# A change to a kernel

A Trainium2 kernel in raw Bass. Each change is traced through the code before it is run; then its result is given, and at the end why.

## The inputs

From the reference program:

~~~python
D_MODEL = 1024
BATCH = 1
SEQ = 1024
DEPTH = 2
DEC_BATCH = 8
DEC_SEQ = 8
PAST_LEN = 4096
PAGE_SIZE = 128
F32 = jnp.float32
EPS = 1e-6
N_EVEN = (DEPTH + 1) // 2
N_ODD = DEPTH // 2
GLA_HEADS = 4
GLA_DK = 64
GLA_DV = 128
GLA_RANK = 16
GLA_TAU = 16.0
GLA_CHUNK = 64
GLA_QK = GLA_HEADS * GLA_DK
GLA_VW = GLA_HEADS * GLA_DV
MLA_HEADS = 8
MLA_NOPE = 64
MLA_ROPE = 32
MLA_V = 64
MLA_QK = MLA_NOPE + MLA_ROPE
MLA_VW = MLA_HEADS * MLA_V
Q_LORA = 384
KV_LORA = 256
ROPE_THETA = 10000.0
Q_BLOCK = 128
EVEN_SPLITS = (GLA_QK, GLA_QK, GLA_VW, GLA_VW, GLA_RANK, Q_LORA, KV_LORA, MLA_ROPE, MLA_VW)
EVEN_IN = sum(EVEN_SPLITS)
EVEN_MIX = GLA_VW + MLA_VW
D_RNN = 1280
RNN_BLOCKS = 10
RNN_BW = D_RNN // RNN_BLOCKS
CONV_W = 4
LRU_C = 8.0
kernel_name = 'hybrid_gla_mla_rglru_step'
~~~

The reference program's inputs, by name, type and shape:

~~~text
x_prompt: float32 [1, 1024, 1024]
x_sample: float32 [8, 8, 1024]
state_gla: float32 [1, 8, 4, 64, 128]
cache_ckv: float32 [1, 320, 128, 256]
cache_kr: float32 [1, 320, 128, 32]
state_rglru_h: float32 [1, 8, 1280]
state_rglru_conv: float32 [1, 8, 3, 1280]
page_table: int32 [8, 32]
ln_even: float32 [1, 1024]
w_in_even: float32 [1, 1024, 2736]
gla_w_f2: float32 [1, 16, 256]
gla_b_f: float32 [1, 256]
gla_out_norm: float32 [1, 128]
mla_q_norm: float32 [1, 384]
mla_kv_norm: float32 [1, 256]
mla_w_uq: float32 [1, 384, 768]
mla_w_ukv: float32 [1, 256, 1024]
mla_qh_norm: float32 [1, 96]
mla_kh_norm: float32 [1, 96]
w_out_even: float32 [1, 1024, 1024]
ln_odd: float32 [1, 1024]
w_in_odd: float32 [1, 1024, 2560]
conv_w: float32 [1, 4, 1280]
conv_b: float32 [1, 1280]
rg_w_a: float32 [1, 10, 128, 128]
rg_b_a: float32 [1, 1280]
rg_w_x: float32 [1, 10, 128, 128]
rg_b_x: float32 [1, 1280]
rg_lambda: float32 [1, 1280]
w_out_odd: float32 [1, 1280, 1024]
~~~

## The kernel

This version passes the check below. Parts that the changes do not touch are left out, as marked.

~~~python
from contextlib import ExitStack
import numpy as np
import concourse.bass as bass
from concourse import mybir
F32 = mybir.dt.float32
F32R = mybir.dt.float32r
I32 = mybir.dt.int32
ALU = mybir.AluOpType
ACT = mybir.ActivationFunctionType
X = mybir.AxisListType.X
EPS = 1e-6
P = 128
DM = 1024
KC = DM // P
SEQ = 1024
NB, NT = 8, 8
NS = NB * NT
TOK = SEQ + NS
PT = SEQ // P
TILES = PT + 1
HG, DK, DV, RANK = 4, 64, 128, 16
# ... lines 22 to 24 left out
HM, NOPE, ROPE, VD = 8, 64, 32, 64
QKD = NOPE + ROPE
QL, KVL = 384, 256
QW = HG * DK
VW = HG * DV
KVROW = KVL + ROPE
# ... lines 31 to 35 left out
PAST, PAGE = 4096, 128
NPG = PAST // PAGE
GP = 4
# ... lines 39 to 46 left out
def rows(t):
    return P if t < PT else NS
def cols(t):
    return slice(t * P, t * P + rows(t))
def over(ap, axis, n):
    a = ap.unsqueeze(axis)
    shape = list(a.shape)
    shape[axis] = n
    return a.broadcast_to(shape)
class Steps:
    def __init__(self, sem):
        self.sem, self.n = sem, 0
# ... lines 59 to 64 left out
        self.nc, self.ctx, self.made = nc, ctx, 0
        self.dve_steps = Steps(self.sem("dve_steps"))
        self.act_steps = Steps(self.sem("act_steps"))
        self.pool_steps = Steps(self.sem("pool_steps"))
    def inverse_root(self, pool, x):
        return pool.tensor_tensor(x, x, self.mhalf[0:x.shape[0], :].broadcast_to(list(x.shape)), ALU.pow)
    def sem(self, name):
        self.made += 1
        return self.ctx.enter_context(self.nc.semaphore(name))
    def sb(self, ctx, name, shape, dt=F32):
        return ctx.enter_context(self.nc.sbuf_tensor(name, shape, dt))
    def ps(self, ctx, name, shape):
        return ctx.enter_context(self.nc.psum_tensor(name, shape, F32))
# ... lines 78 to 81 left out
    def table(name, shape, rows_of=False):
        t = c.sb(c.ctx, name, shape)
        dst = t[:, :, :] if len(shape) == 3 else t[:, :]
        todo.append((dst, d[name].partition_broadcast(P) if rows_of else d[name]))
        return t
    c.ident = table("ident", [P, P])
    c.rot = table("rot", [P, TILES, 2 * ROPE])
    c.out_norm = table("out_norm", [P, DV], True)
    c.q_norm = table("q_norm", [P, QL], True)
    c.kv_norm = table("kv_norm", [P, KVL], True)
    c.qh_norm = table("qh_norm", [P, QKD], True)
    c.kh_norm = table("kh_norm", [P, QKD], True)
# ... lines 94 to 96 left out
    c.gq = c.sb(c.ctx, "gq", [P, QKD])
    c.ones = c.sb(c.ctx, "ones", [P, P])
    c.mhalf = c.sb(c.ctx, "mhalf", [P, 1])
    c.qs_tok = c.sb(c.ctx, "qs_tok", [NS, HM, QKD])
    c.cks = c.sb(c.ctx, "cks", [NS, KVL + 1])
    c.krs = c.sb(c.ctx, "krs", [NS, ROPE])
    c.rks = c.sb(c.ctx, "rks", [NS, HM])
    with nc.Block() as block:
        @block.sync
        def _(sp):
            for dst, src in todo:
                sp.dma_start(dst, src).then_inc(loaded, 16)
            sp.wait_ge(loaded, 16 * len(todo))
        @block.vector
        def _(dve):
            step = c.dve_steps
            dve.wait_ge(loaded, 16 * len(todo))
            step(dve, dve.memset(c.ones[:, :], 1.0))
            step(dve, dve.memset(c.mhalf[:, :], -0.5))
            step(dve, dve.memset(c.cks[:, :], 1.0))
            step(dve, dve.tensor_tensor(c.gq[:, 0:NOPE], c.qh_norm[:, 0:NOPE], c.kh_norm[:, 0:NOPE], ALU.mult))
            step(dve, dve.tensor_copy(c.gq[:, NOPE:], c.qh_norm[:, NOPE:]))
            step(dve, dve.tensor_scalar(c.gq[:, :], c.gq[:, :], QKD ** -0.5, None, ALU.mult))
def norm_transpose(c, tag, src, gain, xT):
    nc = c.nc
    with ExitStack() as ctx:
# ... lines 123 to 126 left out
        ms = c.sb(ctx, tag + "ms", [P, TILES])
        ri = c.sb(ctx, tag + "ri", [P, TILES])
        pt = [c.ps(ctx, f"{tag}pt{i}", [P, KC, P]) for i in range(2)]
        x_in = [c.sem(f"{tag}x_in{i}") for i in range(NX)]
        squares = c.sem(tag + "squares")
# ... lines 132 to 135 left out
        with nc.Block() as block:
            @block.sync
            def _(sp):
                for t in range(TILES):
                    if t >= NX:
                        sp.wait_ge(normed, t - NX + 1)
                    sp.dma_start(xs[0:rows(t), t % NX, :], src(t)).then_inc(x_in[t % NX], 16)
            @block.scalar
            def _(act):
                def square(t):
                    act.wait_ge(x_in[t % NX], 16 * (t // NX + 1))
                    act.activation(sq[0:rows(t), :], xs[0:rows(t), t % NX, :], ACT.Square, scale=DM ** -0.5,
                                   accum_out=ms[0:rows(t), t:t + 1]).then_inc(squares, 1)
                square(0)
                for t in range(TILES):
# ... lines 151 to 156 left out
                    act.activation(xn[0:rows(t), t % 2, :], xs[0:rows(t), t % NX, :], ACT.Copy,
                                   scale=ri[0:rows(t), t:t + 1]).then_inc(normed, 1)
            @block.vector
            def _(dve):
                for t in range(TILES):
                    dve.wait_ge(turned, t + 1)
                    dve.tensor_tensor(xT[:, :, cols(t)], pt[t % 2][:, :, 0:rows(t)],
                                      over(gain[:, :], 2, rows(t)), ALU.mult).then_inc(gained, 1)
            @block.gpsimd
            def _(pool):
                for t in range(TILES):
                    pool.wait_ge(squares, t + 1)
                    c.pool_steps(pool, pool.tensor_scalar(ri[0:rows(t), t:t + 1], ms[0:rows(t), t:t + 1], EPS, None, ALU.add))
                    c.inverse_root(pool, ri[0:rows(t), t:t + 1]).then_inc(roots, 1)
            @block.tensor
            def _(pe):
                for t in range(TILES):
                    pe.wait_ge(normed, t + 1)
                    if t >= 2:
                        pe.wait_ge(gained, t - 1)
                    for k in range(KC):
                        mm = pe.transpose(pt[t % 2][:, k, 0:rows(t)], xn[0:rows(t), t % 2, k * P:(k + 1) * P],
                                          c.ident[0:rows(t), 0:rows(t)])
                    mm.then_inc(turned, 1)
def project_even(c, d, big, cqk, ga, gla_in):
    nc = c.nc
    v, qk, fa = gla_in
    with ExitStack() as ctx:
# ... lines 185 to 189 left out
        w_in = [c.sem("even_w_in0"), c.sem("even_w_in1")]
# ... lines 191 to 199 left out
        with nc.Block() as block:
            @block.sync
            def _(sp):
# ... lines 203 to 215 left out
                sp.wait_ge(gb_out[1], 16 * (TILES // 2))
            @block.tensor
            def _(pe):
                for u, (b, i) in enumerate(units):
# ... lines 220 to 222 left out
                    if b in (0, "fa"):
                        if b == 0:
                            pe.wait_ge(w_in[0], 16)
# ... lines 226 to 233 left out
                    else:
                        pe.wait_ge(w_in[b % 2], 16 * (b // 2 + 1))
# ... lines 236 to 240 left out
                    if (b == 0 and i == 3) or (b not in (0, "fa") and i == TILES - 1):
                        pe.wait_ge(made, u + 1)
                        pe.sem_inc(w_used, 1)
            @block.scalar
            def _(act):
                for u, (b, i) in enumerate(units):
                    act.wait_ge(made, u + 1)
                    z = pz[u % 2]
                    if b in (0, "fa"):
                        m = P if b == 0 else RANK
                        dst = qk[:, i, :] if b == 0 else fa[:, :]
                        scale = DK ** -0.5 if b == 0 and i < 2 else 1.0
                        act.activation(dst, z[0:m, :, :].rearrange("p a n -> p (a n)")[:, 0:TOK], ACT.Copy,
                                       scale=scale).then_inc(kept, 1)
                        continue
                    r = rows(i)
                    if b == 1:
                        dst = v[0:r, i, :]
                    elif b == 2:
                        dst = ga[0:r, i, :]
                    elif b == 3:
                        dst = cqk[0:r, i, 0:QL]
                    elif b == 4:
                        dst = cqk[0:r, i, QL:]
                    else:
                        dst = gbs[0:r, i % 2, :]
# ... lines 267 to 270 left out
def gla_decay(c, d, qk, fa, qm, km, et):
    nc = c.nc
    with ExitStack() as ctx:
# ... lines 274 to 284 left out
        with nc.Block() as block:
            @block.sync
            def _(sp):
                sp.dma_start(wf2[:, :], d["gla_w_f2"]).then_inc(decay_in, 16)
                sp.dma_start(resets[:, :], d["resets"].partition_broadcast(P)).then_inc(decay_in, 16)
            @block.tensor
            def _(pe):
                pe.wait_ge(decay_in, 32)
                for i in range(2):
                    for j, (t0, n) in enumerate(NSPLIT):
                        mm = pe.matmul(pf[i][:, j, 0:n], wf2[:, i * P:(i + 1) * P], fa[:, t0:t0 + n],
                                       start=True, stop=True)
                    mm.then_inc(f_made, 1)
# ... lines 298 to 300 left out
            def _(act):
# ... lines 302 to 308 left out
                act.activation(e[:, :, :], e[:, :, :], ACT.Exp, scale=1 / TAU).then_inc(exped, 1)
                act.wait_ge(arg, 2)
                act.activation(e[:, :, :], e[:, :, :], ACT.Exp, scale=-1 / TAU).then_inc(exped, 1)
                act.wait_ge(arg, 3)
                act.activation(e[:, :, :], g[:, :, :], ACT.Exp, scale=1 / TAU).then_inc(exped, 1)
                act.wait_ge(arg, 4)
                act.activation(e[:, :, :], e[:, :, :], ACT.Exp, scale=1 / TAU).then_inc(exped, 1)
# ... lines 316 to 319 left out
            def _(dve):
# ... lines 321 to 328 left out
                def differ(sign_k, at):
# ... lines 330 to 337 left out
                    dve.sem_inc(arg, 1)
# ... lines 339 to 344 left out
                dve.sem_inc(arg, 1)
                dve.wait_ge(exped, 3)
                step(dve, dve.tensor_tensor(qk[:, 0:2, :], qk[:, 0:2, :], e[:, :, :], ALU.mult))
                for i in range(2):
                    for ee, n, dst in zip(chunks(e, i), (CH, NT), (et[:, i, 0:NCH], et[:, i, NCH:])):
                        step(dve, dve.tensor_copy(dst.unsqueeze(2), ee[:, :, n - 1:n]))
# ... lines 351 to 359 stand in the diff
        a_sb = c.sb(ctx, "a_sb", [P, 2, HG, P])
        k_tok = c.sb(ctx, "k_tok", [P, 2, QW])
        S = c.sb(ctx, "S", [P, 4, 2, 2, DV])
        S0 = c.sb(ctx, "S0", [P, NB, 2, 2, DV])
        sq = c.sb(ctx, "gla_sq", [P, VW])
        o = c.sb(ctx, "gla_o", [P, 2, VW])
        r4 = c.sb(ctx, "gla_r4", [P, TILES, HG])
# ... lines 367 to 375 stand in the diff
        k_made, k_kept = c.sem("k_made"), c.sem("k_kept")
        u_made, s_made = c.sem("u_made"), c.sem("s_made")
        z_made, zk_made = c.sem("z_made"), c.sem("zk_made")
        o_made, o_squared, o_done = c.sem("o_made"), c.sem("o_squared"), c.sem("o_done")
        x_made, x_kept = c.sem("gx_made"), c.sem("gx_kept")
# ... lines 381 to 386 stand in the diff
            def _(sp):
                for dst, name in ((cm, "gla_causal"), (cms, "gla_causal_s"), (rm, "gla_rows")):
                    sp.dma_start(dst[:, :], d[name]).then_inc(gla_in, 16)
                sp.wait_ge(s_zeroed, 1)
                for i, w in enumerate(HALVES):
                    sp.dma_start(S0[w, :, :, i, :], d["state_gla"][w]).then_inc(gla_in, 16)
                sp.wait_ge(s_made, 4 * NC)
                for i, w in enumerate(HALVES):
                    sp.dma_start(d["gla_state"][w, 0], S[w, NCH % 4, :, i, :]).then_inc(state_out, 16)
                    sp.dma_start(d["gla_state"][w, 1:], S0[w, :, :, i, :]).then_inc(state_out, 16)
                sp.wait_ge(state_out, 64)
            @block.tensor
            def _(pe):
                def scores(t):
                    if t >= 1:
                        pe.wait_ge(a_kept, t)
                    for h in range(HG):
                        w = HALVES[h % 2]
# ... lines 405 to 414 stand in the diff
                    pe.wait_ge(k_kept, t + 1)
                    for par in range(2):
# ... lines 417 to 425 left out
                def turn(t):
                    pe.wait_ge(o_done, t + 1)
                    if t >= 1:
                        pe.wait_ge(x_kept, t)
                    for h in range(HG):
                        mm = pe.transpose(px[:, h, 0:rows(t)], o[0:rows(t), t % 2, h * DV:(h + 1) * DV],
                                          c.ident[0:rows(t), 0:rows(t)])
                    mm.then_inc(x_made, 1)
                scores(0)
# ... lines 435 to 443 stand in the diff
                                  start=(h == 0), stop=True, skip_group_check=True)
                    for par in range(2):
                        n = 2 * t + par
                        if n:
                            for i in range(2):
                                mm = pe.matmul(po[HALVES[par], 2 * i:2 * i + 2, :],
                                               qk[:, i, t * P + par * CH:t * P + par * CH + CH],
                                               S[:, n % 4, i, :, :], start=False, stop=True, skip_group_check=True)
                    mm.then_inc(o_made, 1)
                    if t >= 1:
# ... lines 454 to 460 stand in the diff
                        pe.matmul(po[0:NS, 2 * i:2 * i + 2, :], qz[:, i, b, :], S0[:, b, i, :, :],
                                  start=(i == 0 and b == 0), stop=True, skip_group_check=True)
                for h in range(HG):
                    mm = pe.matmul(po[0:NS, h, :], a_sb[0:NS, PT % 2, h, 0:NS], v[0:NS, PT, h * DV:(h + 1) * DV],
# ... lines 465 to 478 left out
            def _(pool):
                for t in range(TILES):
                    r = r4[0:rows(t), t, :]
# ... lines 482 to 494 stand in the diff
                        act.wait_ge(x_made, t)
                        act.activation(big[:, 0:4, cols(t - 1)], px[:, :, 0:P], ACT.Copy).then_inc(x_kept, 1)
                act.wait_ge(x_made, TILES)
                act.activation(big[:, 0:4, cols(PT)], px[:, :, 0:NS], ACT.Copy).then_inc(x_kept, 1)
            @block.vector
            def _(dve):
# ... lines 501 to 509 left out
                def keep(t):
# ... lines 511 to 518 left out
                    dve.scalar_tensor_tensor(out=a_sb[0:r, t % 2, 1:HG:2, 0:r], in0=pa[1][0:r, :, 0:r], scalar=3e38,
                                             in1=over(mask[0:r, :], 1, 2), op0=ALU.min, op1=ALU.mult)\
                       .then_inc(a_kept, 1)
# ... lines 522 to 528 stand in the diff
                        dve.wait_ge(s_made, 4 * n)
                    if NCH > n >= 4:
                        dve.wait_ge(o_made, (n - 4 + 1) // 2 + 1)
                    for i in range(2):
                        for hh, w in enumerate(HALVES):
# ... lines 534 to 536 left out
                            old = S[w, n % 4, i, hh, :] if n < NCH else S0[w, n - NCH, i, hh, :]
                            new = S[w, (n + 1) % 4, i, hh, :] if n < NCH else old
# ... lines 539 to 545 stand in the diff
                                                over(c.out_norm[0:r, :], 1, HG), ALU.mult))
# ... lines 547 to 612 stand in the diff
                sp.dma_start(wuq[:, :, :], d["mla_w_uq"].rearrange("(k p) n -> p k n", p=P)).then_inc(w_in, 16)
                sp.dma_start(wukv[:, :, :], d["mla_w_ukv"].rearrange("(k p) n -> p k n", p=P)).then_inc(w_in, 16)
# ... lines 615 to 748 stand in the diff
    with ExitStack() as ctx:
        causal = c.sb(ctx, "causal", [P, P])
# ... lines 751 to 756 left out
        pt = c.ps(ctx, "att_pt", [P, PT, P])
        po = [c.ps(ctx, f"att_po{i}", [P, 512]) for i in range(2)]
# ... lines 759 to 764 left out
        with nc.Block() as block:
            @block.sync
            def _(sp):
                sp.dma_start(causal[:, :], d["causal"]).then_inc(att_in, 16)
                sp.dma_start(gb[:, 0:PT, :], d["gb"][0:SEQ, :].rearrange("(t p) n -> p t n", p=P)).then_inc(att_in, 16)
# ... lines 770 to 815 left out
            def _(act):
                def keep_out(i):
                    act.wait_ge(o_turned, i + 1)
                    act.activation(big[:, 4:8, cols(i)], pt[:, 0:4, :], ACT.Copy).then_inc(o_kept, 1)
                for n, (i, h) in enumerate(units):
# ... lines 821 to 824 left out
                    act.activation(pr[:, n % 2, 0:length], s[n % 2][:, 0:length], ACT.Exp, bias=mx[:, n:n + 1],
                                   accum_out=den[:, n:n + 1]).then_inc(exped, 1)
# ... lines 827 to 830 left out
            def _(dve):
# ... lines 832 to 851 left out
                for n in range(N + 1):
                    if n + 1 < N:
                        biggest(n + 1)
                    if n < N:
# ... lines 856 to 859 left out
                        dve.tensor_copy(prT[:, n % 2, 0:i + 1, :], pt[:, 0:i + 1, :]).then_inc(t_kept, 1)
                    if n >= 1:
                        weigh(n - 1)
def page_queries(c, d, QS, wk, wkh, wkl, qh, ql, QR, M, ACC):
    nc = c.nc
    with ExitStack() as ctx:
# ... lines 866 to 880 left out
        with nc.Block() as block:
            @block.sync
            def _(sp):
                sp.dma_start(wk[:, :, :], d["mla_w_ukv"].rearrange("(k p) n -> p k n", p=P)).then_inc(q_in, 16)
                sp.dma_start(nmask[:, :], d["new_mask"]).then_inc(q_in, 16)
# ... lines 886 to 927 left out
            def _(act):
                step = c.act_steps
                act.wait_ge(pe_done, 1)
                act.activation(wkT[:, :, :], p4[0:NOPE, :, :], ACT.Copy).then_inc(act_done, 1)
                act.wait_ge(pe_done, 3)
                step(act, act.activation(ckT[:, :, :], pc[:, 0:2, :], ACT.Copy))
                act.activation(krT[:, :], pc[0:ROPE, 2, :], ACT.Copy).then_inc(act_done, 1)
                act.wait_ge(dve_done, 6)
                act.activation(sn[:, :, :], sn[:, :, :], ACT.Exp).then_inc(act_done, 1)
            @block.vector
            def _(dve):
# ... lines 939 to 950 left out
                for j in range(2):
                    src = p4[:, 4 * j:4 * j + 4, :].rearrange("p a n -> p (a n)")
# ... lines 953 to 985 left out
def paged(c, d, wkh, wkl, qh, ql, QR, M, ACC):
    nc = c.nc
    U = NPG // GP
    ROUNDS = NB
    PAGES = U * GP
    KS = 4
# ... lines 992 to 1003 left out
        krr = c.sb(ctx, "krr_p", [P, KS, GP * ROPE])
# ... lines 1005 to 1011 left out
        rk = c.sb(ctx, "rk_p", [P, 2, GP, HM])
# ... lines 1013 to 1020 left out
        pk = [c.ps(ctx, f"pg_k{i}", [P, 512]) for i in range(2)]
        psc = [c.ps(ctx, f"pg_s{i}", [P, GP, HQ]) for i in range(2)]
        pm = c.ps(ctx, "pg_m", [P, 512])
        po = c.ps(ctx, "pg_o", [P, 512])
# ... lines 1025 to 1073 left out
                    def step(ins):
                        ins.then_inc(key_steps, 1)
                        at[0] += 1
                        pool.wait_ge(key_steps, U * per * i + at[0])
# ... lines 1078 to 1280 left out
                        def step(ins):
                            ins.then_inc(loop_steps, 1)
                            at[0] += 1
                            dve.wait_ge(loop_steps, U * LOOP_STEPS * i + (s * LOOP_STEPS + at[0]))
# ... lines 1285 to 1312 left out
                def step(ins):
                    ins.then_inc(loop_steps, 1)
                    after[0] += 1
                    dve.wait_ge(loop_steps, U * LOOP_STEPS * ROUNDS + after[0])
# ... lines 1317 to 1334 left out
            def _(sp):
                sp.dma_start(gb[:, :], d["gb"][SEQ:TOK, :]).then_inc(gin, 16)
# ... lines 1337 to 1376 left out
        py = [c.ps(ctx, f"{tag}py{i}", [P, 2, 512]) for i in range(2)]
        w_in, x_in = c.sem(tag + "w_in"), [c.sem(f"{tag}x_in{i}") for i in range(2)]
# ... lines 1379 to 1396 left out
            def _(pe):
                pe.wait_ge(w_in, 16)
                for t in range(TILES):
                    if t >= 2:
                        pe.wait_ge(summed, t - 1)
                    for a in range(2):
                        for k in range(kc):
                            mm = pe.matmul(py[t % 2][0:rows(t), a, :], xT[:, k, cols(t)],
                                           wo[:, k, a * 512:(a + 1) * 512], start=(k == 0), stop=(k == kc - 1))
                    mm.then_inc(made, 1)
            @block.vector
            def _(dve):
                for t in range(TILES):
                    r = rows(t)
                    dve.wait_ge(made, t + 1)
                    dve.wait_ge(x_in[t % 2], 16 * (t // 2 + 1))
                    if t >= 2:
                        dve.wait_ge(stored[t % 2], 16 * (t // 2))
                    dve.tensor_tensor(y[0:r, t % 2, :], py[t % 2][0:r, :, :].rearrange("p a n -> p (a n)"),
                                      xs[0:r, t % 2, :], ALU.add).then_inc(summed, 1)
def rglru(c, d, big, yT):
    nc = c.nc
    HIST = CW - 1
    with ExitStack() as ctx:
# ... lines 1421 to 1446 left out
        w_in = [c.sem("rg_w_in0"), c.sem("rg_w_in1")]
# ... lines 1448 to 1454 left out
        with nc.Block() as block:
# ... lines 1456 to 1475 left out
            def _(pe):
                with pe.Fori(0, RB // 2) as i:
                    for s in range(2):
                        n = 2 * i + s
                        pe.wait_ge(w_in[s], 64 * i + 64)
# ... lines 1481 to 1495 left out
            def _(act):
# ... lines 1497 to 1499 left out
                act.activation(t1[:, :], t1[:, :], ACT.Exp, scale=-1.0).then_inc(prep, 1)
                act.wait_ge(prep, 2)
                with act.Fori(0, RB // 2) as i:
                    for s in range(2):
# ... lines 1504 to 1508 left out
                        act.activation(up[:, HIST:], flat(pz[0])[:, 0:SEQ], ACT.Copy).then_inc(u_kept, 1)
# ... lines 1510 to 1520 left out
                        act.activation(a[:, :], r[:, :], ACT.Exp, scale=sp8[:, 0, bass.ds(n, 1)]).then_inc(a_made, 1)
                        act.activation(th[:, :], r[:, :], ACT.Tanh, scale=sp8[:, 1, bass.ds(n, 1)]).then_inc(a_made, 1)
# ... lines 1523 to 1525 left out
            def _(dve):
# ... lines 1527 to 1544 left out
                dve.sem_inc(y_made, 2)
                dve.sem_inc(u_kept, 1)
                dve.sem_inc(g_kept, 1)
                dve.sem_inc(gates, 2)
                dve.sem_inc(prep, 1)
                with dve.Fori(0, RB // 2) as i:
                    for s in range(2):
# ... lines 1552 to 1583 left out
                        dve.sem_inc(b_in, 1)
# ... lines 1585 to 1601 left out
def program(nc, d):
    with ExitStack() as outer:
# ... lines 1604 to 1611 left out
        big = c.sb(outer, "big", [P, KC, TOK])
        norm_transpose(c, "n1_", x_in, c.ln_even, big)
        with ExitStack() as even:
# ... lines 1615 to 1620 stand in the diff
                    qk = c.sb(g, "qk", [P, 4, TOK])
                    fa = c.sb(g, "fa", [RANK, TOK])
                    project_even(c, d, big, cqk, ga, (v, qk, fa))
                    qm = c.sb(g, "qm", [P, 2, TOK])
# ... lines 1625 to 1635 stand in the diff
            wkh = c.sb(even, "wk_high", [P, 2, HM * NOPE], F32R)
            wkl = c.sb(even, "wk_low", [P, 2, HM * NOPE], F32R)
            qh = c.sb(even, "qabs_high", [P, 2, NB, HQ], F32R)
# ... lines 1639 to 1651 left out
def constants():
    half = ROPE // 2
    inv = (10000.0 ** (-np.arange(half, dtype=np.float64) / half)).astype(np.float32)
    def rot(pos):
# ... lines 1656 to 1658 left out
    pos = np.concatenate([np.arange(SEQ), PAST + np.arange(NS) % NT, np.zeros(P - NS)])
# ... lines 1660 to 1713 left out
    for name, shape in OUTPUTS.items():
        d[name] = nc.dram_tensor("out_" + name, shape, F32, kind="ExternalOutput").ap()
    for name, shape in SCRATCH.items():
# ... lines 1717 to 1729 left out
~~~

## The check

Each version is built for the chip and then run in the instruction-level simulator with its race detector on. The run must end, and the outputs must be finite and agree with the reference within bounds. A version can fail by a data race, a semaphore race, a deadlock, NaN or inf, wrong values, a read of memory that it has not written, or a refusal by the build. The simulator fills memory that was never written with NaN and refuses most reads of bytes that still belong to an earlier tile.

## Change 1, to the kernel above

~~~diff
--- before.py
+++ after.py
@@ -351,9 +351,10 @@
                 differ(True, "end")
                 dve.wait_ge(exped, 4)
                 step(dve, dve.tensor_tensor(qk[:, 2:4, :], qk[:, 2:4, :], e[:, :, :], ALU.mult))
-def gla(c, d, big, ga, v, qk, qm, km, et):
+def gla(c, d, big, ga, v, qk, qm, km, et, cqk, lat):
     nc = c.nc
     with ExitStack() as ctx:
+        csq = c.sb(ctx, "csq", [P, QL])
         cm = c.sb(ctx, "gla_causal", [P, P])
         cms = c.sb(ctx, "gla_causal_s", [NS, NS])
         rm = c.sb(ctx, "gla_row_mask", [NS, NB])
@@ -367,9 +368,9 @@
         qz = c.sb(ctx, "gla_qz", [P, 2, NB, NS])
         kz = c.sb(ctx, "gla_kz", [NS, NB, QW])
         pa = [c.ps(ctx, f"pa{i}", [P, 2, P]) for i in range(2)]
-        pk = [c.ps(ctx, f"pk{i}", [P, QW]) for i in range(2)]
+        pk = c.ps(ctx, "pk", [P, QW])
         pu = [c.ps(ctx, f"pu{i}", [P, 2, DV]) for i in range(2)]
-        po = c.ps(ctx, "po", [P, HG, DV])
+        pos = [c.ps(ctx, f"po{i}", [P, HG, DV]) for i in range(2)]
         px = c.ps(ctx, "px", [P, HG, P])
         gla_in = c.sem("gla_in")
         a_made, a_kept = c.sem("a_made"), c.sem("a_kept")
@@ -381,6 +382,7 @@
         state_out = c.sem("gla_state_out")
         s_zeroed = c.sem("s_zeroed")
         o_summed, o_rooted = c.sem("o_summed"), c.sem("o_rooted")
+        latents_squared = c.sem("latents_squared")
         NC = NCH + NB
         with nc.Block() as block:
             @block.sync
@@ -405,10 +407,10 @@
                         mm = pe.matmul(pa[h % 2][0:rows(t), h // 2, 0:rows(t)], km[w, h // 2, cols(t)],
                                        qm[w, h // 2, cols(t)], start=True, stop=True)
                     mm.then_inc(a_made, 1)
-                    if t >= 2:
-                        pe.wait_ge(k_kept, t - 1)
+                    if t >= 1:
+                        pe.wait_ge(k_kept, t)
                     for i in range(2):
-                        mm = pe.transpose(pk[t % 2][0:rows(t), i * P:(i + 1) * P], qk[:, 2 + i, cols(t)],
+                        mm = pe.transpose(pk[0:rows(t), i * P:(i + 1) * P], qk[:, 2 + i, cols(t)],
                                           c.ident[:, :])
                     mm.then_inc(k_made, 1)
                 def updates(t):
@@ -435,9 +437,10 @@
                 for t in range(PT):
                     scores(t + 1)
                     updates(t)
+                    po = pos[t % 2]
                     pe.wait_ge(a_kept, t + 1)
-                    if t >= 1:
-                        pe.wait_ge(o_done, t)
+                    if t >= 2:
+                        pe.wait_ge(o_done, t - 1)
                     pe.wait_ge(s_made, 4 * (2 * t + 1))
                     for h in range(HG):
                         pe.matmul(po[:, h, :], a_sb[:, t % 2, h, :], v[:, t, h * DV:(h + 1) * DV],
@@ -454,7 +457,8 @@
                         turn(t - 1)
                 pe.wait_ge(a_kept, PT + 1)
                 pe.wait_ge(z_made, 1)
-                pe.wait_ge(o_done, PT)
+                po = pos[PT % 2]
+                pe.wait_ge(o_done, PT - 1)
                 pe.wait_ge(gla_in, 80)
                 for i in range(2):
                     for b in range(NB):
@@ -482,13 +486,26 @@
                     pool.wait_ge(o_summed, t + 1)
                     c.pool_steps(pool, pool.tensor_scalar(r, r, EPS, None, ALU.add))
                     c.inverse_root(pool, r).then_inc(o_rooted, 1)
+                pool.wait_ge(latents_squared, 1)
+                c.pool_steps(pool, pool.tensor_scalar(lat[:, 0:PT, 0:2], lat[:, 0:PT, 0:2], EPS, None, ALU.add))
+                c.pool_steps(pool, pool.tensor_scalar(lat[0:NS, PT:, 0:2], lat[0:NS, PT:, 0:2], EPS, None, ALU.add))
+                for m in (lat[:, 0:PT, 0:2], lat[0:NS, PT:, 0:2]):
+                    c.pool_steps(pool, pool.tensor_tensor(m, m, over(c.mhalf[0:m.shape[0], :], 1, m.shape[1])
+                                                          .broadcast_to(list(m.shape)), ALU.pow))
             @block.scalar
             def _(act):
                 for t in range(TILES):
                     r = rows(t)
+                    for i, (a, b) in enumerate(((0, QL), (QL, QL + KVL), (QL + KVL, QL + KVROW))):
+                        n = (QL, KVL, QKD)[i]
+                        c.act_steps(act, act.activation(csq[0:r, 0:b - a], cqk[0:r, t, a:b], ACT.Square,
+                                                        scale=n ** -0.5, accum_out=lat[0:r, t, i:i + 1]))
+                    if t == PT:
+                        act.sem_inc(latents_squared, 1)
+                    po = pos[t % 2]
                     act.wait_ge(o_made, t + 1)
                     if t >= 1:
-                        act.wait_ge(o_done, t)
+                        act.wait_ge(o_summed, t)
                     act.activation(sq[0:r, :], po[0:r, :, :].rearrange("p h n -> p (h n)"), ACT.Square,
                                    scale=DV ** -0.5).then_inc(o_squared, 1)
                     if t >= 1:
@@ -522,7 +539,7 @@
                     dve.wait_ge(k_made, t + 1)
                     if t >= 2:
                         dve.wait_ge(u_made, 2 * (t - 1))
-                    dve.tensor_copy(k_tok[0:r, t % 2, :], pk[t % 2][0:r, :]).then_inc(k_kept, 1)
+                    dve.tensor_copy(k_tok[0:r, t % 2, :], pk[0:r, :]).then_inc(k_kept, 1)
                 def state(n):
                     dve.wait_ge(u_made, n + 1)
                     if n:
@@ -539,7 +556,7 @@
                             dve.scalar_tensor_tensor(out=new, in0=old, scalar=et[w, i, n:n + 1],
                                                      in1=pu[n % 2][w, i, :], op0=ALU.mult, op1=ALU.add)\
                                .then_inc(s_made, 1)
-                def finish(t):
+                def sums(t):
                     r = rows(t)
                     step(dve, dve.tensor_tensor(ga[0:r, t, :].rearrange("p (h n) -> p h n", h=HG),
                                                 ga[0:r, t, :].rearrange("p (h n) -> p h n", h=HG),
@@ -547,66 +564,69 @@
                     dve.wait_ge(o_squared, t + 1)
                     dve.tensor_reduce(r4[0:r, t, :], sq[0:r, :].rearrange("p (h n) -> p h n", h=HG), X, ALU.add)\
                        .then_inc(o_summed, 1)
+                def finish(t):
+                    r = rows(t)
                     dve.wait_ge(o_rooted, t + 1)
                     if t >= 2:
                         dve.wait_ge(x_made, t - 1)
                     ov = o[0:r, t % 2, :].rearrange("p (h n) -> p h n", h=HG)
-                    step(dve, dve.tensor_tensor(ov, po[0:r, :, :], over(r4[0:r, t, :], 2, DV), ALU.mult))
+                    step(dve, dve.tensor_tensor(ov, pos[t % 2][0:r, :, :], over(r4[0:r, t, :], 2, DV), ALU.mult))
                     dve.tensor_tensor(o[0:r, t % 2, :], o[0:r, t % 2, :], ga[0:r, t, :], ALU.mult).then_inc(o_done, 1)
                 keep(0)
                 for t in range(PT):
                     keep(t + 1)
                     state(2 * t)
                     state(2 * t + 1)
-                    finish(t)
+                    if t >= 1:
+                        finish(t - 1)
+                    sums(t)
                 dve.wait_ge(k_kept, TILES)
                 for b in range(NB):
                     last = dve.tensor_scalar(kz[:, b, :], k_tok[0:NS, PT % 2, :], rm[:, b:b + 1], None, ALU.mult)
                 last.then_inc(zk_made, 1)
+                finish(PT - 1)
+                sums(PT)
                 dve.wait_ge(o_made, TILES)
                 for b in range(NB):
                     state(NCH + b)
                 finish(PT)
-def rotate(dve, step, out, x, a, b, rot):
+def rotate(dve, step, out, x, a, b, rot, each=False):
     n, h = x.shape[1], ROPE // 2
-    step(dve, dve.tensor_tensor(a, x, over(rot[:, 0:ROPE], 1, n), ALU.mult))
-    step(dve, dve.tensor_tensor(b[:, :, 0:h], x[:, :, h:], over(rot[:, ROPE:ROPE + h], 1, n), ALU.mult))
-    step(dve, dve.tensor_tensor(b[:, :, h:], x[:, :, 0:h], over(rot[:, ROPE + h:], 1, n), ALU.mult))
+    def r(lo, hi):
+        return rot[:, :, lo:hi] if each else over(rot[:, lo:hi], 1, n)
+    step(dve, dve.tensor_tensor(a, x, r(0, ROPE), ALU.mult))
+    step(dve, dve.tensor_tensor(b[:, :, 0:h], x[:, :, h:], r(ROPE, ROPE + h), ALU.mult))
+    step(dve, dve.tensor_tensor(b[:, :, h:], x[:, :, 0:h], r(ROPE + h, 2 * ROPE), ALU.mult))
     return dve.tensor_tensor(out, a, b, ALU.add)
-def mla_heads(c, d, cqk, QT, QS, KT, VB):
+def mla_heads(c, d, cqk, lat, QT, QS, KT, VB):
     nc = c.nc
     with ExitStack() as ctx:
         wuq = c.sb(ctx, "wuq", [P, 3, HM * QKD])
         wukv = c.sb(ctx, "wukv", [P, 2, HM * (NOPE + VD)])
-        csq = c.sb(ctx, "csq", [P, QL])
-        ms = c.sb(ctx, "mla_ms", [P, 2, 3])
-        cn = c.sb(ctx, "cn", [P, QL + KVL])
-        cT = c.sb(ctx, "cT", [P, 5, P])
-        q = c.sb(ctx, "q", [P, HM, QKD])
-        k = c.sb(ctx, "k", [P, HM, QKD])
+        cT = c.sb(ctx, "cT", [P, 2, 5, P])
+        q = c.sb(ctx, "q", [P, 2, HM, QKD])
+        k = c.sb(ctx, "k", [P, 2, HM, QKD])
         sqq = c.sb(ctx, "sqq", [P, HM, QKD])
         sqk = c.sb(ctx, "sqk", [P, HM, NOPE])
-        rqk = c.sb(ctx, "rqk", [P, 2, HM])
-        rq, rk = rqk[:, 0, :], rqk[:, 1, :]
-        krr = c.sb(ctx, "krr", [P, 1, ROPE])
+        rqk = c.sb(ctx, "rqk", [P, 2, 2, HM])
+        krr = c.sb(ctx, "krr", [P, TILES, ROPE])
         ta = c.sb(ctx, "ta", [P, HM, ROPE])
         tb = c.sb(ctx, "tb", [P, HM, ROPE])
-        pt = c.ps(ctx, "mla_pt", [P, 8, P])
+        pt = c.ps(ctx, "mla_pt", [P, HM, P])
         pq = c.ps(ctx, "mla_pq", [P, 2, 512])
         pkv = c.ps(ctx, "mla_pkv", [P, 2, 512])
         ph = c.ps(ctx, "mla_ph", [P, HM, P])
         w_in = c.sem("mla_w_in")
-        squares, cn_made, cn_turned, ct_kept = (c.sem("mla_" + n) for n in ("squares", "cn_made", "cn_turned", "ct_kept"))
-        qkv_made, qkv_kept = c.sem("qkv_made"), c.sem("qkv_kept")
-        heads_made, heads_turned, heads_kept = c.sem("heads_made"), c.sem("heads_turned"), c.sem("heads_kept")
+        cn_made, cn_turned, ct_kept = (c.sem("mla_" + n) for n in ("cn_made", "cn_turned", "ct_kept"))
+        qkv_made, q_kept, kv_kept = c.sem("qkv_made"), c.sem("q_kept"), c.sem("kv_kept")
+        heads_made = c.sem("heads_made")
+        q_turned, k_turned, QT_kept, KT_kept = (c.sem("heads_" + n) for n in ("q_turned", "k_turned", "QT_kept", "KT_kept"))
         ckv_out = c.sem("ckv_out")
-        c_rooted, h_summed, h_rooted = c.sem("c_rooted"), c.sem("h_summed"), c.sem("h_rooted")
+        h_summed, h_rooted = c.sem("h_summed"), c.sem("h_rooted")
         def kv4(n):
             return pkv[0:n, :, :].rearrange("p a (h w) -> p a h w", w=NOPE + VD)
         def four(ap):
             return ap.rearrange("p (a h) w -> p a h w", a=2)
-        def turns(t):
-            return 2 * t + (2 if t < PT else 1)
         with nc.Block() as block:
             @block.sync
             def _(sp):
@@ -615,134 +635,140 @@
                 for t in range(TILES):
                     sp.wait_ge(cn_made, t + 1)
                     dst = d["ckv_p"][cols(t), :] if t < PT else d["ckv_s"]
-                    sp.dma_start(dst, cn[0:rows(t), QL:]).then_inc(ckv_out, 16)
+                    sp.dma_start(dst, cqk[0:rows(t), t, QL:QL + KVL]).then_inc(ckv_out, 16)
                 sp.wait_ge(ckv_out, 16 * TILES)
             @block.tensor
             def _(pe):
-                pe.wait_ge(w_in, 32)
                 def latents(t):
                     r = rows(t)
                     pe.wait_ge(cn_made, t + 1)
                     if t >= 1:
                         pe.wait_ge(ct_kept, t)
+                    if t >= 3:
+                        pe.wait_ge(KT_kept, t - 2)
                     for j in range(5):
-                        mm = pe.transpose(pt[:, j, 0:r], cn[0:r, j * P:(j + 1) * P], c.ident[0:r, 0:r])
+                        mm = pe.transpose(pt[:, j, 0:r], cqk[0:r, t, j * P:(j + 1) * P], c.ident[0:r, 0:r])
                     mm.then_inc(cn_turned, 1)
-                def heads(t):
+                def heads(t, then):
                     r = rows(t)
                     pe.wait_ge(heads_made, t + 1)
-                    for n, src in enumerate((q, k) if t < PT else (q,)):
-                        if turns(t) - 2 + n >= 1 and (t or n):
-                            pe.wait_ge(heads_kept, 2 * t + n)
+                    if t >= 1:
+                        pe.wait_ge(QT_kept, t)
+                    for h in range(HM):
+                        mm = pe.transpose(ph[0:QKD, h, 0:r], q[0:r, t % 2, h, :], c.ident[0:r, 0:r])
+                    mm.then_inc(q_turned, 1)
+                    if t < PT:
+                        pe.wait_ge(ct_kept, then)
                         for h in range(HM):
-                            mm = pe.transpose(ph[0:QKD, h, 0:r], src[0:r, h, :], c.ident[0:r, 0:r])
-                        mm.then_inc(heads_turned, 1)
+                            mm = pe.transpose(pt[0:QKD, h, 0:r], k[0:r, t % 2, h, :], c.ident[0:r, 0:r])
+                        mm.then_inc(k_turned, 1)
+                latents(0)
+                pe.wait_ge(w_in, 32)
                 for t in range(TILES):
                     r = rows(t)
-                    latents(t)
                     pe.wait_ge(ct_kept, t + 1)
                     if t >= 1:
-                        pe.wait_ge(qkv_kept, t)
+                        pe.wait_ge(q_kept, t)
                     for a in range(2):
                         for j in range(3):
-                            pe.matmul(pq[0:r, a, 0:4 * QKD], cT[:, j, 0:r], wuq[:, j, a * 4 * QKD:(a + 1) * 4 * QKD],
-                                      start=(j == 0), stop=(j == 2))
+                            pe.matmul(pq[0:r, a, 0:4 * QKD], cT[:, t % 2, j, 0:r],
+                                      wuq[:, j, a * 4 * QKD:(a + 1) * 4 * QKD], start=(j == 0), stop=(j == 2))
+                    if t >= 1:
+                        pe.wait_ge(kv_kept, t)
                     for a in range(2):
                         for j in range(2):
-                            mm = pe.matmul(pkv[0:r, a, :], cT[:, 3 + j, 0:r], wukv[:, j, a * 512:(a + 1) * 512],
+                            mm = pe.matmul(pkv[0:r, a, :], cT[:, t % 2, 3 + j, 0:r], wukv[:, j, a * 512:(a + 1) * 512],
                                            start=(j == 0), stop=(j == 1))
                     mm.then_inc(qkv_made, 1)
-                    heads(t)
+                    if t + 1 < TILES:
+                        latents(t + 1)
+                    if t >= 1:
+                        heads(t - 1, min(t + 2, TILES))
+                heads(PT, TILES)
             @block.gpsimd
             def _(pool):
+                for t in range(TILES):
+                    pool.wait_ge(h_summed, t + 1)
+                    c.inverse_root(pool, rqk[0:rows(t), t % 2].rearrange("p a h -> p (a h)")).then_inc(h_rooted, 1)
+            @block.scalar
+            def _(act):
                 def latents(t):
-                    m = ms[0:rows(t), t % 2, 0:2]
-                    pool.wait_ge(squares, t + 1)
-                    c.pool_steps(pool, pool.tensor_scalar(m, m, EPS, None, ALU.add))
-                    c.inverse_root(pool, m).then_inc(c_rooted, 1)
+                    act.wait_ge(cn_turned, t + 1)
+                    if t >= 2:
+                        act.wait_ge(qkv_made, t - 1)
+                    act.activation(cT[:, t % 2, :, 0:rows(t)], pt[:, 0:5, 0:rows(t)], ACT.Copy).then_inc(ct_kept, 1)
+                def heads(t):
+                    act.wait_ge(q_turned, t + 1)
+                    act.activation(QT[:, :, cols(t)] if t < PT else QS[:, :, :], ph[0:QKD, :, 0:rows(t)], ACT.Copy)\
+                       .then_inc(QT_kept, 1)
+                    if t < PT:
+                        act.wait_ge(k_turned, t + 1)
+                        act.activation(KT[:, :, cols(t)], pt[0:QKD, :, 0:rows(t)], ACT.Copy).then_inc(KT_kept, 1)
                 latents(0)
                 for t in range(TILES):
+                    r = rows(t)
+                    act.wait_ge(qkv_made, t + 1)
+                    if t >= 2:
+                        act.wait_ge(q_turned, t - 1)
+                        act.wait_ge(k_turned, t - 1)
+                    if t >= 1:
+                        act.wait_ge(h_summed, t)
+                    pq4 = pq[0:r, :, 0:4 * QKD].rearrange("p a (h w) -> p a h w", w=QKD)
+                    act.activation(four(q[0:r, t % 2]), pq4, ACT.Copy)
+                    act.activation(four(sqq[0:r, :, :]), pq4, ACT.Square, scale=QKD ** -0.5).then_inc(q_kept, 1)
                     if t + 1 < TILES:
                         latents(t + 1)
-                    pool.wait_ge(h_summed, t + 1)
-                    c.inverse_root(pool, rqk[0:rows(t), :, :]).then_inc(h_rooted, 1)
-            @block.scalar
-            def _(act):
-                step = c.act_steps
-                def sums(t):
-                    r = rows(t)
-                    if t >= 2:
-                        act.wait_ge(cn_made, t - 1)
-                    for i, (a, b) in enumerate(((0, QL), (QL, QL + KVL), (QL + KVL, QL + KVROW))):
-                        n = (QL, KVL, QKD)[i]
-                        step(act, act.activation(csq[0:r, 0:b - a], cqk[0:r, t, a:b], ACT.Square, scale=n ** -0.5,
-                                                 accum_out=ms[0:r, t % 2, i:i + 1]))
-                    act.sem_inc(squares, 1)
-                sums(0)
-                for t in range(TILES):
-                    r = rows(t)
-                    act.wait_ge(cn_turned, t + 1)
+                    if t < PT:
+                        act.activation(VB[0:r, t, :].rearrange("p (a h w) -> p a h w", a=2, w=VD),
+                                       kv4(r)[:, :, :, NOPE:], ACT.Copy)
+                    act.activation(four(sqk[0:r, :, :]), kv4(r)[:, :, :, 0:NOPE], ACT.Square, scale=QKD ** -0.5)
+                    act.activation(four(k[0:r, t % 2, :, 0:NOPE]), kv4(r)[:, :, :, 0:NOPE], ACT.Copy).then_inc(kv_kept, 1)
                     if t >= 1:
-                        act.wait_ge(qkv_made, t)
-                    act.activation(cT[:, :, 0:r], pt[:, 0:5, 0:r], ACT.Copy).then_inc(ct_kept, 1)
-                    if t + 1 < TILES:
-                        if t >= 1:
-                            act.wait_ge(heads_made, t)
-                        sums(t + 1)
-                    act.wait_ge(qkv_made, t + 1)
-                    if t >= 1:
-                        act.wait_ge(heads_turned, turns(t - 1))
-                    pq4 = pq[0:r, :, 0:4 * QKD].rearrange("p a (h w) -> p a h w", w=QKD)
-                    step(act, act.activation(four(q[0:r, :, :]), pq4, ACT.Copy))
-                    step(act, act.activation(four(sqq[0:r, :, :]), pq4, ACT.Square, scale=QKD ** -0.5))
-                    step(act, act.activation(four(sqk[0:r, :, :]), kv4(r)[:, :, :, 0:NOPE], ACT.Square, scale=QKD ** -0.5))
-                    if t < PT:
-                        step(act, act.activation(VB[0:r, t, :].rearrange("p (a h w) -> p a h w", a=2, w=VD),
-                                                 kv4(r)[:, :, :, NOPE:], ACT.Copy))
-                    step(act, act.activation(four(k[0:r, :, 0:NOPE]), kv4(r)[:, :, :, 0:NOPE], ACT.Copy))
-                    act.sem_inc(qkv_kept, 1)
-                    act.wait_ge(heads_turned, 2 * t + 1)
-                    act.activation(QT[:, :, cols(t)] if t < PT else QS[:, :, :], ph[0:QKD, :, 0:r], ACT.Copy).then_inc(heads_kept, 1)
-                    if t < PT:
-                        act.wait_ge(heads_turned, 2 * t + 2)
-                        act.activation(KT[:, :, cols(t)], ph[0:QKD, :, 0:r], ACT.Copy).then_inc(heads_kept, 1)
+                        heads(t - 1)
+                heads(PT)
             @block.vector
             def _(dve):
                 step = c.dve_steps
+                def latents(t):
+                    r = rows(t)
+                    dve.scalar_tensor_tensor(out=cqk[0:r, t, 0:QL], in0=cqk[0:r, t, 0:QL], scalar=lat[0:r, t, 0:1],
+                                             in1=c.q_norm[0:r, :], op0=ALU.mult, op1=ALU.mult)
+                    ckv = cqk[0:r, t, QL:QL + KVL]
+                    dve.scalar_tensor_tensor(out=ckv, in0=ckv, scalar=lat[0:r, t, 1:2],
+                                             in1=c.kv_norm[0:r, :], op0=ALU.mult, op1=ALU.mult).then_inc(cn_made, 1)
+                latents(0)
+                latents(1)
+                for tt, r in ((slice(0, PT), P), (slice(PT, TILES), NS)):
+                    n = tt.stop - tt.start
+                    g = krr[0:r, tt, :]
+                    step(dve, dve.tensor_tensor(g, cqk[0:r, tt, QL + KVL:], over(c.kh_norm[0:r, NOPE:], 1, n), ALU.mult))
+                    step(dve, rotate(dve, step, g, g, ta[0:r, 0:n, :], tb[0:r, 0:n, :], c.rot[0:r, tt, :], True))
                 for t in range(TILES):
                     r = rows(t)
-                    m = ms[0:r, t % 2, :]
-                    dve.wait_ge(c_rooted, t + 1)
-                    if t >= 1:
-                        dve.wait_ge(cn_turned, t)
-                        dve.wait_ge(ckv_out, 16 * t)
-                    step(dve, dve.scalar_tensor_tensor(out=cn[0:r, 0:QL], in0=cqk[0:r, t, 0:QL], scalar=m[:, 0:1],
-                                                       in1=c.q_norm[0:r, :], op0=ALU.mult, op1=ALU.mult))
-                    step(dve, dve.scalar_tensor_tensor(out=cn[0:r, QL:], in0=cqk[0:r, t, QL:QL + KVL], scalar=m[:, 1:2],
-                                                       in1=c.kv_norm[0:r, :], op0=ALU.mult, op1=ALU.mult))
-                    dve.sem_inc(cn_made, 1)
-                    step(dve, dve.tensor_tensor(krr[0:r, 0, :], cqk[0:r, t, QL + KVL:], c.kh_norm[0:r, NOPE:], ALU.mult))
-                    step(dve, rotate(dve, step, krr[0:r, :, :], krr[0:r, :, :], ta[0:r, 0:1, :], tb[0:r, 0:1, :],
-                                     c.rot[0:r, t, :]))
-                    dve.wait_ge(qkv_kept, t + 1)
-                    step(dve, dve.tensor_reduce(rq[0:r, :], sqq[0:r, :, :], X, ALU.add))
-                    step(dve, dve.tensor_scalar(rq[0:r, :], rq[0:r, :], EPS, None, ALU.add))
-                    step(dve, dve.tensor_reduce(rk[0:r, :], sqk[0:r, :, :], X, ALU.add))
-                    dve.tensor_scalar(rk[0:r, :], rk[0:r, :], m[:, 2:3], EPS, ALU.add, ALU.add).then_inc(h_summed, 1)
+                    qt, kt = q[0:r, t % 2], k[0:r, t % 2]
+                    rq, rk = rqk[0:r, t % 2, 0, :], rqk[0:r, t % 2, 1, :]
+                    if t + 2 < TILES:
+                        latents(t + 2)
+                    dve.wait_ge(q_kept, t + 1)
+                    step(dve, dve.tensor_reduce(rq, sqq[0:r, :, :], X, ALU.add))
+                    step(dve, dve.tensor_scalar(rq, rq, EPS, None, ALU.add))
+                    dve.wait_ge(kv_kept, t + 1)
+                    step(dve, dve.tensor_reduce(rk, sqk[0:r, :, :], X, ALU.add))
+                    dve.tensor_scalar(rk, rk, lat[0:r, t, 2:3], EPS, ALU.add, ALU.add).then_inc(h_summed, 1)
+                    step(dve, dve.tensor_tensor(qt, qt, over(c.gq[0:r, :], 1, HM), ALU.mult))
                     dve.wait_ge(h_rooted, t + 1)
-                    step(dve, dve.tensor_tensor(q[0:r, :, :], q[0:r, :, :], over(rq[0:r, :], 2, QKD), ALU.mult))
-                    step(dve, dve.tensor_tensor(q[0:r, :, :], q[0:r, :, :], over(c.gq[0:r, :], 1, HM), ALU.mult))
-                    step(dve, rotate(dve, step, q[0:r, :, NOPE:], q[0:r, :, NOPE:], ta[0:r, :, :], tb[0:r, :, :],
+                    step(dve, dve.tensor_tensor(qt, qt, over(rq, 2, QKD), ALU.mult))
+                    step(dve, rotate(dve, step, qt[:, :, NOPE:], qt[:, :, NOPE:], ta[0:r, :, :], tb[0:r, :, :],
                                      c.rot[0:r, t, :]))
                     if t < PT:
-                        step(dve, dve.tensor_tensor(k[0:r, :, 0:NOPE], k[0:r, :, 0:NOPE], over(rk[0:r, :], 2, NOPE), ALU.mult))
-                        step(dve, dve.tensor_tensor(k[0:r, :, NOPE:], krr[0:r, :, :].broadcast_to([r, HM, ROPE]),
-                                                    over(rk[0:r, :], 2, ROPE), ALU.mult))
+                        dve.tensor_tensor(kt[:, :, 0:NOPE], kt[:, :, 0:NOPE], over(rk, 2, NOPE), ALU.mult)
+                        step(dve, dve.tensor_tensor(kt[:, :, NOPE:], over(krr[0:r, t, :], 1, HM), over(rk, 2, ROPE),
+                                                    ALU.mult))
                     else:
-                        step(dve, dve.tensor_copy(c.qs_tok[:, :, :], q[0:r, :, :]))
-                        step(dve, dve.tensor_copy(c.cks[:, 0:KVL], cn[0:r, QL:]))
-                        step(dve, dve.tensor_copy(c.krs[:, :], krr[0:r, 0, :]))
-                        step(dve, dve.tensor_copy(c.rks[:, :], rk[0:r, :]))
+                        step(dve, dve.tensor_copy(c.qs_tok[:, :, :], qt))
+                        step(dve, dve.tensor_copy(c.cks[:, 0:KVL], cqk[0:r, t, QL:QL + KVL]))
+                        step(dve, dve.tensor_copy(c.krs[:, :], krr[0:r, t, :]))
+                        step(dve, dve.tensor_copy(c.rks[:, :], rk))
                     dve.sem_inc(heads_made, 1)
 def prompt_attention(c, d, big, QT, KT, VB, gb):
     nc = c.nc
@@ -1615,6 +1641,7 @@
             QS = c.sb(even, "QS", [QKD, HM, NS])
             with ExitStack() as m:
                 cqk = c.sb(m, "cqk", [P, TILES, QL + KVROW])
+                lat = c.sb(m, "latent_roots", [P, TILES, 3])
                 with ExitStack() as g:
                     ga = c.sb(g, "ga", [P, TILES, VW])
                     v = c.sb(g, "v", [P, TILES, VW])
@@ -1625,11 +1652,11 @@
                     km = c.sb(g, "km", [P, 2, TOK])
                     et = c.sb(g, "et", [P, 2, NCH + NB])
                     gla_decay(c, d, qk, fa, qm, km, et)
-                    gla(c, d, big, ga, v, qk, qm, km, et)
+                    gla(c, d, big, ga, v, qk, qm, km, et, cqk, lat)
                 QT = c.sb(m, "QT", [QKD, HM, SEQ])
                 KT = c.sb(m, "KT", [QKD, HM, SEQ])
                 VB = c.sb(m, "VB", [P, PT, HM * VD])
-                mla_heads(c, d, cqk, QT, QS, KT, VB)
+                mla_heads(c, d, cqk, lat, QT, QS, KT, VB)
                 gb = c.sb(m, "gb", [P, PT, VW])
                 prompt_attention(c, d, big, QT, KT, VB, gb)
             wk = c.sb(even, "wk", [P, 2, HM * (NOPE + VD)])
~~~

### Trace

1. Inventory of the diff.
   - `gla` signature and SBUF: new `cqk`, `lat` arguments; new `csq` [P,384].
   - `gla` PSUM: `pk` pair becomes one tensor, `po` becomes `pos` pair.
   - `gla` semaphores: new `latents_squared`.
   - `gla` PE: `k_kept` and `o_done` waits change.
   - `gla` Pool: roots of `lat`.
   - `gla` ACT: latent squares; `o_done` wait becomes `o_summed`.
   - `gla` DVE: `finish` is split into `sums` and a delayed `finish`.
   - `rotate`: `each` mode.
   - `mla_heads`: latents normalised in place in `cqk`; `cT`, `q`, `k`, `rqk` doubled; `krr` for all tiles; keys turned through `pt`; new semaphores; PE, ACT and DVE streams reordered.
   - `program`: `lat` allocated under `m` and passed to both.

2. PSUM in `gla`. Before: pa 2, pk 2, pu 2, po 1, px 1, eight tensors. After: 2+1+2+2+1, again eight, none above 2 KiB. If each tensor takes a bank, that is eight banks. The allocator's rounding is not printed; the pk-for-po exchange fits bank rounding. In `mla_heads`, pt, pq, pkv and ph are 4 KiB each: eight banks, unchanged.

3. SBUF. Visible `gla` peak per partition: big 34816, constants about 11816, QS 2048, cqk and lat 24300, ga and v 36864, qk 17408, fa 4352, qm and km 17408, et 192, gla tensors about 51632. That is about 200836 against about 212,800, with a few small tables unseen. `mla_heads`: 154900 standing plus 43264 is 198164. Growth in `gla` is about 1.6 KB. Space holds.

4. Single `pk`. Is it overwritten before the copy? `scores(t)` waits `k_kept >= t`; `keep(t-1)` gives the t-th increment. For t=1 that is `keep(0)`, run before the DVE loop. `keep(t)` is at DVE iteration t-1, while `scores(t+1)` is at PE iteration t, so no cycle arises.

5. `pos` slots. PE at t=2 writes slot 0 after `o_done >= 1`, i.e. `finish(0)`; at t=7 it needs 6 (`finish(5)`); at PT it needs 7 (`finish(6)`), the last user of slot 0. `finish(t)` waits `o_rooted`, which follows `o_summed` and the ACT square, so ACT has read the bank as well. ACT squaring tile t+1 uses the other bank from DVE in `finish(t)`.

6. `sq`. ACT square t now waits `o_summed >= t`, produced by the reduce in `sums(t-1)`, the reader of `sq`. That closes it.

7. Deadlock in `gla`? Middle trip t=3. DVE: keep(4), state(6), state(7), finish(2), sums(3). finish(2) needs `o_rooted` 3, from sums(2) a trip earlier, and `x_made` 1. PE then makes o_made 4 after `s_made >= 28`, and turn(2) waits `o_done` 3, from finish(2). ACT squares tile 3, giving o_squared 4 for sums(3), then waits `x_made` 3. Tail: finish(7), then sums(8) needs `o_made` 9. The PE matmuls for that need o_done 7, a_kept 9, z_made and gla_in, none of which follows sums(8) in the printed lines. The turn order in the left-out tail is unseen; turn(7) needs o_done 8, already given by finish(7).

8. `o`, `S` and `a_sb`. `finish(t)` keeps `x_made >= t-1` for its slot. sums(t-1) still waits o_squared t, hence o_made t, before keep(t+1) writes `a_sb`, so moving `finish` does not loosen that reuse. The S ring keeps its own o_made wait.

9. `lat`. ACT writes three columns for each of nine tiles, each stepped, then `sem_inc(latents_squared, 1)` at t=8. Step increments come from the instructions themselves, so the plain sem_inc after the step's wait is safe. Pool adds EPS to columns 0 and 1 and raises them to -0.5, each stepped. The exponent has shape [r,n,1] broadcast to [r,n,2]; `m.shape[1]` is 8, then 1. All operands are SBUF. Column 2 stays a raw sum, used later with `ALU.add, ALU.add` EPS, as before. Rows 64 and up of tile 8 are neither written nor read.

10. `mla_heads` DVE latents. The first multiply has no increment; the second carries `cn_made`. The Trainium skill's ScalarE/VectorE rule (PSUM page) makes the queue strict FIFO, and the held-instruction and drain text does not promise visibility for a dependent DVE read. The two multiplies touch disjoint columns, and neither reads the other. Does the increment cover the first for PE? The printed `kz` loop, eight DVE writes with `last.then_inc`, uses the same signalling; FIFO execution is the support, and this is a residual risk. DVE's own read of `cqk` at t=8 comes many waited steps after latents(8), issued at t=6.

11. `krr`. For `tt` 0..8, n=8 fits `ta` [P,8,32]; the second group has n=1. `each=True` slices `rot[:, :, lo:hi]`, matching [r,n,32]. It reads columns from 640 on, which latents never writes. Every dependent operation is stepped.

12. `pt` sharing. PE order: L0, proj0, L1, proj1, L2, H0, proj2, L3, H1. K0 waits ct_kept 3 (L0 to L2 copied). L3 waits ct_kept 3 and KT_kept 1. In general L(t+1) waits KT_kept t-1, while K turns issued so far number t-1: exact. H7 waits ct_kept min(10,9)=9, and L8 was issued at t=7. H8 has no K turn.

13. Other buffers. cT slot (t+1)%2: ACT waits qkv_made t, the last reader's count. q and k slots: ACT at t waits q_turned and k_turned t-1, which is tile t-2; at t=8 it asks k_turned 7 of 8. sqq and sqk: h_summed t. pq: q_kept; pkv: kv_kept; ph: QT_kept. DVE touches no PSUM here, and ACT and PE meet only on separate banks.

14. Deadlock in `mla_heads`? ACT t=0 copies q, then L1 needs cn_turned 2; PE issues L1 after proj0. ACT t=1 needs h_summed 1, from q_kept and kv_kept 1; then L2, then heads(0) needs q_turned 1, which needs heads_made 1 after h_rooted 1. At t=2 PE L3 wants KT_kept 1, given at ACT t=1. At t=8 proj8 wants ct_kept 9, q_kept 8 and kv_kept 8, all given at t=7. It closes.

15. `rqk`. The slot rearranged to 16 contiguous values holds rq and rk, both summed before `h_summed`. DVE touches only `qt` until h_rooted. Multiplying by gq before the root commutes, since sqq came from the raw values.

16. Removed waits. `cn_turned` and `ckv_out` guarded a reused `cn`; each tile of `cqk` is now its own place and is written once. The final `ckv_out` total remains. Semaphores grow by two; the whole count cannot be formed from the printed lines.

17. Forecast. No printed line leads to a failure. The riskiest new access is the key turn into `pt`, closed by `pe.wait_ge(ct_kept, then)` together with `pe.wait_ge(KT_kept, t - 2)`. Remaining risks are bank rounding, the semaphore total and unstepped pairs such as the two latents multiplies. A pass is expected.

Verdict before the run: it passes the check (chance of passing: 83 in 100).

### Result

The version failed with a data race.

~~~text
PsumBankConflict: PSUM bank conflict (core 0): PE WRITE(mla_pt) and the earlier Activation READ(mla_pt) both use PSUM bank 0, partitions 0-31, and nothing orders them: the earlier instruction is Activation instruction #186 and engine PE is only synchronized with Activation instructions through #185.
Prior Instruction I-2581 : ACT Activation wait:S[heads_k_turned]>=7 out=[dt.float32@KT_set+768:[[8192, 96], [1024, 8], [1, 128]]] in=[dt.float32@mla_pt_set:[[1024, 96], [1, 1024]], 0, 1, 0] func=ActivationFunctionType.Copy  update:S[heads_KT_kept]++1
Current Instruction I-2422 :  PE Matmult wait:S[mla_ct_kept]>=9 out=[dt.float32@mla_pt_set:[[1024, 96], [1, 128]]] in=[dt.float32@ident_set:[[128, 128], [1, 128]], dt.float32@k_set+768:[[1536, 128], [1, 96]]] start_tensor_calc=True stop_tensor_calc=True is_transpose=True tile_size=(128, 128) tile_position=(0, 0) 
~~~

## Trying a fix

The message sets PE's transpose into `mla_pt`, waiting `mla_ct_kept` >= 9, against Activation #186, the copy behind `heads_k_turned` >= 7: the key copy of tile 6. PE is synchronized through #185 only. At t=7 PE issues `latents(8)`, which waits `KT_kept` 6, then the key turn of tile 6. At t=8 there is no `latents(9)`, so `heads(7, 9)` meets a `ct_kept` already at 9 from the copy before the key copy of tile 6. `min(t + 2, TILES)` in the change thus leaves the last key turn unguarded; step 12 accepted that clamp. Earlier turns are covered through `latents(t + 2)`, which waits `KT_kept` t. A repair must make key turn t wait for t key copies. Placing it in `heads` states that for every tile; `ph` already has its own `QT_kept` wait.

~~~diff
--- before.py
+++ after.py
@@ -660,4 +660,6 @@
                     if t < PT:
                         pe.wait_ge(ct_kept, then)
+                        if t >= 1:
+                            pe.wait_ge(KT_kept, t)
                         for h in range(HM):
                             mm = pe.transpose(pt[0:QKD, h, 0:r], k[0:r, t % 2, h, :], c.ident[0:r, 0:r])
~~~

Key turn 7 now waits `KT_kept` 7, incremented by the very copy that the message names. Activation makes that copy at its t=7 from key turn 6, which PE issued earlier, so no cycle forms. For tiles 1 to 6 the wait repeats what `latents` already waited for. No semaphore or buffer is added. What remains is a fault hidden in the last tile or in later value checks; the streams there look closed. Chance of passing: 90 in 100.

The patched version passed the check.

The run confirms that the pair was the fault; the patched version was not run on a chip. The patch cures it: key turn 7 waits for the copy that empties `pt`. For tiles 1 to 6 the line repeats order that `latents(t + 2)` already brings. It gives up only the overlap of key turn 7 with the key copy of tile 6, which shared a tensor and was the fault itself.

## Why change 1 failed

By the Trainium skill's PSUM page, a TensorE write and a ScalarE read of one bank and quadrant need an order.

The old kernel turned keys through `ph` behind `pe.wait_ge(heads_kept, 2 * t + n)`, one count over query and key copies.

On a chip nothing orders the pair either. An overlap raises `PSUM_COLLISION` and can spoil KT of tile 6. DVE's long chain before `heads_made` 8 may usually hide it (not run).

The trace in hindsight. Step 12 stopped short at "H7 waits ct_kept min(10,9)=9, and L8 was issued at t=7". Those words hold, but they check only that the latents in `pt` had been copied, not that tile 6's keys had been. Step 12 counted `KT_kept` for the L turns, never for one key turn after another. Listing ACT trip 7 (`latents(8)`, the kv copies, then the QT and KT copies of tile 6) would have shown it.

Step 13's "ACT and PE meet only on separate banks" is false: PE writes and ACT reads all four PSUM tensors of `mla_heads`, and the pair in `pt` had no order.

Step 17 picked the right access but closed it with `pe.wait_ge(KT_kept, t - 2)`. That wait stands in `latents`, and its last value is 6, where 7 is needed.

Step 14's deadlock walk and step 16's semaphore growth of two recount correctly.

To carry over. When two kinds of data take turns in one buffer, check each write against the last reader of either kind. Where a wait's count is clamped at the loop's end, redo the last trip in the reader engine's program order.
